# A change to a kernel

A Trainium2 kernel in Tile for eight cores. Each change is traced through the code before it is run; then its result is given, and at the end why.

## The inputs

From the reference program:

~~~python
D_MODEL = 1024
BATCH = 1
SEQ = 2048
DEPTH = 1
D_MIX = D_MODEL
D_MLSTM = D_MIX // 2
D_CONV = D_MIX - D_MLSTM
N_MLSTM_HEADS = 4
HEAD_DIM = D_MLSTM // N_MLSTM_HEADS
N_CONV_GROUPS = 4
CONV_GROUP_DIM = D_CONV // N_CONV_GROUPS
CONV_WIDTH = 31
QK_CONV_WIDTH = 4
CHUNK = 128
D_FF = 4 * D_MODEL
EPS = 1e-6
D_IN_PROJ = 4 * D_MLSTM + 2 * N_MLSTM_HEADS + 2 * D_CONV
kernel_name = "hybrid_mlstm_conformerconv_sqrelu_sandwich"
_drawn_inputs = setup_float32
def setup_float32(seed: int = 0) -> dict:
    key = jax.random.key(0)
    ks = jax.random.split(key, 20)
    f32 = jnp.float32
    def gain(k, shape):
        return (1.0 + 0.1 * jax.random.normal(k, shape)).astype(f32)
    def dense(k, shape, fan_in):
        return (jax.random.normal(k, shape) * fan_in ** -0.5).astype(f32)
    f_bias = jnp.linspace(3.0, 6.0, N_MLSTM_HEADS)[None, :] + 0.1 * jax.random.normal(ks[4], (DEPTH, N_MLSTM_HEADS))
    i_bias = 0.1 * jax.random.normal(ks[5], (DEPTH, N_MLSTM_HEADS))
    return {
        "x": jax.random.normal(ks[0], (BATCH, SEQ, D_MODEL), f32),
        "pre_mix_norm_w": gain(ks[1], (DEPTH, D_MODEL)),
        "w_in": dense(ks[2], (DEPTH, D_MODEL, D_IN_PROJ), D_MODEL),
        "qk_conv_w": dense(ks[3], (DEPTH, QK_CONV_WIDTH, 2 * D_MLSTM), QK_CONV_WIDTH),
        "qk_conv_b": (0.02 * jax.random.normal(ks[6], (DEPTH, 2 * D_MLSTM))).astype(f32),
        "gate_bias": jnp.concatenate([i_bias, f_bias], axis=-1).astype(f32),
        "mlstm_norm_w": gain(ks[7], (DEPTH, D_MLSTM)),
        "conv_w": dense(ks[8], (DEPTH, CONV_WIDTH, D_CONV), CONV_WIDTH),
        "conv_b": (0.02 * jax.random.normal(ks[9], (DEPTH, D_CONV))).astype(f32),
        "conv_norm_w": gain(ks[10], (DEPTH, D_CONV)),
        "conv_norm_b": (0.02 * jax.random.normal(ks[11], (DEPTH, D_CONV))).astype(f32),
        "w_out": dense(ks[12], (DEPTH, D_MIX, D_MODEL), D_MIX),
        "post_mix_norm_w": gain(ks[13], (DEPTH, D_MODEL)),
        "pre_mlp_norm_w": gain(ks[14], (DEPTH, D_MODEL)),
        "w_ff1": dense(ks[15], (DEPTH, D_MODEL, D_FF), D_MODEL),
        "w_ff2": dense(ks[16], (DEPTH, D_FF, D_MODEL), D_FF),
        "post_mlp_norm_w": gain(ks[17], (DEPTH, D_MODEL)),
    }
def setup_float32(seed=0):
    import zlib
    import numpy as np
    out = dict(_drawn_inputs(seed))
    spreads = {}
    factors = {'qk_conv_b': 4.72, 'conv_norm_b': 4.86}
    for name, (base, spread) in spreads.items():
        noise = np.random.default_rng([zlib.crc32(name.encode()), seed]).standard_normal(out[name].shape)
        drawn = base * np.exp(spread * noise) if base else spread * noise
        out[name] = __import__('jax').numpy.asarray(drawn.astype(out[name].dtype))
    for name, factor in factors.items():
        out[name] = (out[name] * factor).astype(out[name].dtype)
    return out
def setup_inputs():
    return {k: jnp.asarray(v).astype(jnp.bfloat16) for k, v in setup_float32(0).items()}
~~~

## The kernel

This version passes the check below. Parts that the changes do not touch are left out, as marked.

~~~python
import math
import numpy as np
import concourse.bass as bass
from concourse import mybir
from concourse.expressions import smax
from concourse.libnrt import PhysicalAddress
from concourse.replica_groups import get_dma_mask_from_physical, logical_to_physical_core_id
BF = mybir.dt.bfloat16
F32 = mybir.dt.float32
A = mybir.AluOpType
AF = mybir.ActivationFunctionType
ET = mybir.EngineType
EPS = 1e-6
GROUPS = [list(range(8))]
LNS = math.log(0.25 * 128.0 ** -0.5)
def input_shard_spec():
    return {}
def _bf16_table():
    t = np.zeros((128, 864), np.float32)
    t[:, 0:128] = np.eye(128)
    s = np.arange(128)
    t[:, 224:352] = np.where(s[:, None] > s[None, :], -1e30, 0.0)
    for h in range(4):
        for k in (h, 32 + h, 64 + h):
            t[k, 352 + 128 * h:352 + 128 * (h + 1)] = 1.0
    t[:, 128:192] = (s[:, None] % 64 == np.arange(64)[None, :])
    t[:, 192:224] = (s[:, None] % 32 == np.arange(32)[None, :])
    return t
def _rank_table():
    t = np.zeros((8, 128, 48), np.float32)
    for r in range(8):
        t[r, :, 0] = 1.0 if r > 0 else 0.0
        t[r, :, 8:16] = (np.arange(8) < r)[None, :]
        t[r, :, 16:24] = np.where(np.arange(8) < r, 0.0, -1e30)[None, :]
        for q in range(3):
            for h in range(4):
                t[r, 32 * q + h, 32 + 4 * q + h] = 1.0
        t[r, :, 24:28] = (np.arange(128)[:, None] == np.arange(4)[None, :])
    return t.reshape(8 * 128, 48)
def kernel(tc, ins, outs):
    nc = tc.nc
    out = outs[0]
    V, S, P, T = nc.vector, nc.scalar, nc.gpsimd, nc.tensor
# ... lines 44 to 46 left out
    w_in = ins["w_in"][0].rearrange("(k p) e -> p k e", p=128)
    w_out = ins["w_out"][0].rearrange("(k p) e -> p k e", p=128)
# ... lines 49 to 57 left out
    ):
        sb = tc.alloc_tile_pool(name="act1", bufs=1)
        def mm(name, shape=(128, 512)):
            return pmm.tile(list(shape), F32, tag="mm", name=name)
        warm = cst.tile([128, 8], F32, name="warm")
        V.memset(warm[:], 0.0)
        S.activation(warm[:, 0:1], warm[:, 1:2], AF.Softplus)
        wz = wk.tile([128, 512], BF, tag="jk", bufs=2, name="wz")
        V.memset(wz[:], 0.0)
        cw = cst.tile([32, 512], BF, name="cw")
        V.memset(cw[:], 0.0)
        halfc = cst.tile([128, 8], F32, name="halfc")
        V.memset(halfc[:], -0.5)
        pid = nc.sync.partition_id()
        xt = [sb.tile([128, 1024], BF, name=f"x{j}") for j in range(2)]
        xh = sb.tile([32, 1024], BF, name="xh")
# ... lines 74 to 76 left out
        rt = cst.tile([128, 48], F32, name="rt")
        nc.sync.dma_start(out=rt[:], in_=rt_d[bass.ds(pid * 128, 128), :])
        bi = cst.tile([128, 224], BF, name="bi")
        P.dma_start(out=bi[:], in_=bt_d[:, 0:224])
        ident, eye2, eye32 = bi[:, 0:128], bi[:, 128:192], bi[:, 192:224]
        def vec(nm):
            src = ins[nm][0]
            return src.rearrange("t (k p) -> (t k) p", p=128) if nm == "qk_conv_w" else src.rearrange("(k p) -> k p", p=128)
        vra = cst.tile([48, 128], BF, name="vra")
        vrb = cst.tile([24, 128], BF, name="vrb")
        for nm, o, n in (("pre_mix_norm_w", 0, 8), ("qk_conv_b", 8, 8), ("qk_conv_w", 16, 32)):
            P.dma_start(out=vra[o:o + n, :], in_=vec(nm))
        P.dma_start(out=cw[0:31, :], in_=ins["conv_w"][0])
        wg = cst.tile([128, 8, 8], BF, name="wg")
        nc.sync.dma_start(out=wg[:], in_=w_in[:, :, 2048:2056])
        def wload(src):
            t = wts.tile([128, 8, 512] if src.shape[1] == 8 else [128, 4, 1024], BF, tag="w", name="w")
            nc.sync.dma_start(out=t[:], in_=src)
            return t
        w_k = wload(w_in[:, :, 512:1024])
        gb = cst.tile([4, 2], BF, name="gb")
        nc.sync.dma_start(out=gb[:], in_=ins["gate_bias"][0].rearrange("(g h) -> h g", g=2))
        bt = cst.tile([128, 640], BF, name="bt")
        nc.sync.dma_start(out=bt[:], in_=bt_d[:, 224:864])
        maskneg = bt[:, 0:128]
        def sel(h):
            return bt[:, 128 + 128 * h:256 + 128 * h]
        w_v = wload(w_in[:, :, 1024:1536])
        for nm, o, n in (("mlstm_norm_w", 0, 4), ("conv_norm_w", 4, 4), ("conv_norm_b", 8, 4), ("pre_mlp_norm_w", 12, 8), ("conv_b", 20, 4)):
            nc.sync.dma_start(out=vrb[o:o + n, :], in_=vec(nm))
        w_q = wload(w_in[:, :, 0:512])
        w_ga = wload(w_in[:, :, 2568:3080])
        w_va = wload(w_in[:, :, 2056:2568])
        w_o = wload(w_in[:, :, 1536:2048])
        def pw_half(out_, in_, n=1):
            P.tensor_tensor(out_, in_, halfc[0:in_.shape[0], 0:n], A.pow)
        pwm = mm("pwm")
        for _ in range(10):
            T.matmul(pwm[:], wz[:, 0:128], wz[:], start=True, stop=True)
        hA = sb.tile([128, 5, 290], BF, name="hA")
        hB = sb.tile([128, 3, 290], BF, name="hB")
        def hT(k, a, b):
            return hA[:, k, a:b] if k < 5 else hB[:, k - 5, a:b]
        vt = cst.tile([128, 48], F32, name="vt")
        vt2 = cst.tile([128, 24], F32, name="vt2")
# ... lines 122 to 126 left out
        def pn_sq(i):
            t, p, _ = xs[i]
            ss = wk.tile([128, 2], F32, tag="ss", bufs=3, name="ss")
            jk = wk.tile([128, 512], BF, tag="jk", bufs=2, name="jk")
            jk2 = wk.tile([128, 512], BF, tag="jk2", bufs=1, name="jk2")
            S.activation(jk[0:p, :], t[:, 0:512], AF.Square, scale=1.0 / 32, accum_out=ss[0:p, 0:1])
            V.scalar_tensor_tensor(jk2[0:p, :], t[:, 512:1024], 1.0 / 1024, t[:, 512:1024], A.mult, A.mult, accum_out=ss[0:p, 1:2])
            ms = wk.tile([128, 2], F32, tag="ms", bufs=3, name="ms")
# ... lines 135 to 139 left out
        def pn_x(i):
            t, p, _ = xs[i]
            xq = wk.tile([128, 1024], BF, tag="xn", name="xq")
            V.tensor_scalar(xq[0:p, :], t[:], msq[i][0:p, 1:2], None, A.mult)
            xqs.append(xq)
        def pn_t(i):
            _, p, _ = xs[i]
            tp = ptp.tile([128, 5, 128], BF, tag="tp", name="tp")
            tq = pmm.tile([128, 3, 128], BF, tag="mm", name="tq")
            for k in range(8):
                dst = tp[:, k, 0:p] if k < 5 else tq[:, k - 5, 0:p]
                T.transpose(dst, xqs[i][0:p, 128 * k:128 * (k + 1)], bi[0:p, 0:p])
            tps.append((tp, tq))
        def pn_e(i):
            _, p, off = xs[i]
            for k in range(5, 8):
                S.activation(hB[:, k - 5, off:off + p], tps[i][1][:, k - 5, 0:p], AF.Copy, scale=pmw[:, k:k + 1])
            V.tensor_tensor(hA[:, :, off:off + p], tps[i][0][:, :, 0:p], pmw[:, 0:5].unsqueeze(2).to_broadcast([128, 5, p]), A.mult)
        pn_sq(0)
        pn_sq(1)
        pv = ptp.tile([128, 1024], BF, tag="tp", name="pv")
# ... lines 161 to 174 left out
        w2c = cst.tile([128, 16, 8], BF, name="w2c")
        S.activation(w2c[:], pw[:], AF.Copy, scale=0.5)
        WD = cst.tile([128, 16, 8, 32], BF, name="WD")
        def wd(g):
            P.tensor_tensor(WD[:, 4 * g:4 * g + 4].rearrange("p a b c -> p (a b) c"), eye32.unsqueeze(1).to_broadcast([128, 32, 32]),
                            w2c[:, 4 * g:4 * g + 4].rearrange("p a b -> p (a b)").unsqueeze(2).to_broadcast([128, 32, 32]), A.mult)
        I4 = rt[0:4, 24:28]
        S12 = rt[0:68, 32:44]
        gbf = cst.tile([4, 2], F32, name="gbf")
        gbn = cst.tile([4, 1], F32, name="gbn")
        zer = sb.tile([4, 256], F32, name="zer")
        P.memset(zer[:], 0.0)
        P.tensor_copy(gbf[:], gb[:])
        P.tensor_scalar(gbn[:], gbf[:, 1:2], -1.0, None, A.mult)
        pay = sb.tile([128, 4, 130], BF, name="pay")
        P.memset(pay[:], 0.0)
        R = sb.tile([128, 256], BF, name="R")
        P.memset(R[:], 0.0)
        va = sb.tile([128, 2, 4, 130], BF, name="va")
        P.memset(va[:, :, :, 128:130], 1.0)
        u = sb.tile([128, 4, 290], BF, name="u")
        P.memset(u[:, :, 288:290], 0.0)
        US = sb.tile([128, 16, 266], BF, name="US")
        ones4 = cst.tile([4, 128], F32, name="ones4")
        P.memset(ones4[:], 1.0)
        lns = cst.tile([128, 1], F32, name="lns")
        P.memset(lns[:], LNS)
        def row(name, n=256):
            return sb.tile([4, n], F32, name=name)
        pgi, pgf = mm("pgi", (4, 256)), mm("pgf", (4, 256))
        for c in range(2):
            for (pg, c0) in ((pgf, 4), (pgi, 0)):
# ... lines 207 to 211 left out
        stk = sb.tile([68, 256], F32, name="stk")
        P.memset(stk[:], 0.0)
        stk2 = sb.tile([68, 256], F32, name="stk2")
        P.memset(stk2[:], 0.0)
        aa, wrow = stk[0:4, :], stk[32:36, :]
        S.activation(sp[:], pgf[:], AF.Softplus, scale=-1.0, bias=gbn[:])
        V.tensor_tensor_scan(nb[:], sp[:], zer[:], 0.0, A.add, A.add)
        V.scalar_tensor_tensor(aa, pgi[:], gbf[:, 0:1], nb[:], A.add, A.add)
        V.tensor_tensor_scan(mm_[:], aa, aa, -1e30, A.max, A.max)
        sw = row("sw")
        V.tensor_scalar(sw[:], aa, mm_[:, 255:256], None, A.subtract)
        S.activation(wrow, sw[:], AF.Exp)
        gpay = sb.tile([4, 2], F32, name="gpay")
        P.tensor_tensor(gpay[:, 0:1], mm_[:, 255:256], nb[:, 255:256], A.subtract)
        P.tensor_scalar(gpay[:, 1:2], nb[:, 255:256], -1.0, None, A.mult)
        gev = sb.tile([4, 8, 2], F32, name="gev")
        every = sb.tile([128, 8, 520], BF, name="every")
        r1, r2 = row("r1"), row("r2")
        hi, mi = sb.tile([4, 256], BF, name="hi"), sb.tile([4, 256], BF, name="mi")
        P.tensor_scalar(hi[:], mm_[:], -1.0, None, A.mult)
        P.tensor_copy(R[0:4, :], hi[:])
        P.tensor_tensor(r1[:], mm_[:], hi[:], A.add)
        P.tensor_scalar(mi[:], r1[:], -1.0, None, A.mult)
        P.tensor_copy(R[32:36, :], mi[:])
        P.tensor_tensor(r2[:], r1[:], mi[:], A.add)
        P.tensor_scalar(R[64:68, :], r2[:], -1.0, None, A.mult)
        def qk_mm(w, h, ch):
            ps = mm("pqk")
            for k in range(8):
                T.matmul(ps[:, 0:259], w[:, k, 128 * h:128 * (h + 1)], hT(k, 29, 288), start=(k == 0), stop=(k == 7))
            z = wk.tile([128, 256], F32, tag="z", bufs=4, name="z")
            S.activation(z[:], ps[:, 0:256], AF.Identity, scale=qcw[:, ch:ch + 1], bias=qcb[:, ch:ch + 1])
            return ps, z
        def qk_tap(ps, z, ch, j):
            V.scalar_tensor_tensor(z[:], ps[:, j:j + 256], qcw[:, 8 * j + ch:8 * j + ch + 1], z[:], A.mult, A.add)
        def qk_act(z, dst):
            tq = wk.tile([128, 256], F32, tag="tq", name="tq")
            S.activation(tq[:], z[:], AF.Tanh, scale=0.5)
            V.scalar_tensor_tensor(dst, tq[:], 1.0, z[:], A.add, A.mult)
        def q_tile(h):
            ps, z = qk_mm(w_q, h, h)
            for j in range(1, 4):
                qk_tap(ps, z, h, j)
            qk_act(z, qT[:, h, :])
        kT = sb.tile([128, 4, 256], BF, name="kT")
        qT = sb.tile([128, 4, 256], BF, name="qT")
        for hp in range(2):
            pz = [qk_mm(w_k, 2 * hp + i, 4 + 2 * hp + i) for i in range(2)]
            for j in range(1, 4):
                for i in range(2):
                    qk_tap(*pz[i], 4 + 2 * hp + i, j)
            for i in range(2):
                qk_act(pz[i][1], kT[:, 2 * hp + i, :])
        wd(0)
        for c in range(2):
            ps = mm("pv_")
            for k in range(8):
                T.matmul(ps[:], hT(k, 32 + 128 * c, 160 + 128 * c), w_v[:, k, :], start=(k == 0), stop=(k == 7))
            S.copy(va[:, c, :, 0:128], ps[:].rearrange("p (h e) -> p h e", h=4))
        pc = mm("pc")
        for c in range(2):
            T.matmul(pc[:, 8 * c:8 * c + 8], stk[0:36, 128 * c:128 * c + 128], S12[0:36, 0:8], start=True, stop=True)
        pv2 = ptp.tile([128, 1024], BF, tag="tp", name="pv2")
        T.transpose(pv2[:, 0:24], vrb[:], bi[0:24, 0:24])
        acol = sb.tile([128, 2, 8], F32, name="acol")
        V.tensor_copy(acol[:].rearrange("p a b -> p (a b)"), pc[:, 0:16])
        S.copy(vt2[:], pv2[:, 0:24])
        def vg(g):
            pga, pva = mm("pga"), mm("pva")
            for (ps, w) in ((pga, w_ga), (pva, w_va)):
                for k in range(8):
                    T.matmul(ps[:, 0:288], w[:, k, 128 * g:128 * (g + 1)], hT(k, 0, 288), start=(k == 0), stop=(k == 7))
            th = wk.tile([128, 288], BF, tag="th", name="th")
            S.activation(th[:], pga[:, 0:288], AF.Tanh, scale=0.5)
            V.scalar_tensor_tensor(u[:, g, 0:288], th[:], 1.0, pva[:, 0:288], A.add, A.mult)
        uD = nc.dram_tensor("u_shift", [2, 256, 290], BF)
        def shift(g):
            d = uD[g // 2]
            nc.sync.dma_start(out=d.rearrange("(g p) t -> p g t", p=128), in_=u[:, g:g + 2, :])
            for s in range(4):
                nc.sync.dma_start(out=US[32 * s:32 * s + 32, 4 * g:4 * g + 8, :], in_=d.rearrange("(k p) t -> p k t", p=32)[:, :, 8 * s:8 * s + 266])
        EE = []
        for h in range(4):
            pe = mm("pe")
            T.matmul(pe[:, 0:256], sel(h), R[:, 0:256], start=True, stop=False)
            T.matmul(pe[:, 0:128], ident, maskneg, start=False, stop=True)
            T.matmul(pe[:, 256:384], sel(h), R[:, 128:256], start=True, stop=False)
            T.matmul(pe[:, 256:384], ident, maskneg, start=False, stop=True)
            E = sb.tile([128, 384], BF, name=f"E{h}")
            S.activation(E[:, 0:256], pe[:, 0:256], AF.Exp, bias=acol[:, 0, h:h + 1])
            S.activation(E[:, 256:384], pe[:, 256:384], AF.Exp, bias=acol[:, 1, h:h + 1])
            EE.append(E)
        vg(0)
        kw = sb.tile([128, 2, 4, 128], BF, name="kw")
        for c in range(2):
            tp = ptp.tile([128, 8, 128], BF, tag="tp", name="tpk")
            for h in range(4):
                T.transpose(tp[:, h, :], kT[:, h, 128 * c:128 * c + 128], ident)
            V.tensor_tensor(kw[:, c, :, :], tp[:, 0:4, :], acol[:, c, 4:8].unsqueeze(2).to_broadcast([128, 4, 128]), A.mult)
        q_tile(0)
        for hp in range(2):
            ps = mm("pst")
            for h2 in range(2):
                h = 2 * hp + h2
                for c in range(2):
                    T.matmul(ps[:, 129 * h2:129 * h2 + 129], kw[:, c, h, :], va[:, c, h, 0:129], start=(c == 0), stop=(c == 1))
            S.copy(pay[:, 2 * hp:2 * hp + 2, 0:129], ps[:, 0:258].rearrange("p (h e) -> p h e", h=2))
        with tc.collective(replica_groups=GROUPS, shared_outs=[gev[:], every[:]], sems=2) as cc:
            i0 = cc.remote_dma_broadcast_einops(gev[:], gpay[:], remote_sem=cc.sems[0], repeat="R p f -> S p R f")
            i1 = cc.remote_dma_broadcast_einops(every[:], pay[:].rearrange("p h e -> p (h e)"), remote_sem=cc.sems[1], repeat="R p f -> S p R f")
            cc.wait_inc(cc.sems[0], i0, acquire=[gev[:]])
            wd(1)
            cc.wait_inc(cc.sems[1], i1, acquire=[every[:]])
        wd(2)
        wd(3)
        vg(1)
        shift(0)
        pre, wl, suml, msk = (sb.tile([4, 8], F32, name=n) for n in ("pre", "wl", "suml", "msk"))
        Bv, Mv = gev[:, :, 1], gev[:, :, 0]
        z8 = cst.tile([4, 8], F32, name="z8")
        V.memset(z8[:], 0.0)
        V.tensor_tensor_scan(pre[:], Bv, z8[:], 0.0, A.add, A.add)
        V.tensor_tensor(msk[:], Bv, rt[0:4, 8:16], A.mult)
        pr = sb.tile([4, 2], F32, name="pr")
        V.tensor_reduce(pr[:, 0:1], msk[:], mybir.AxisListType.X, A.add)
        V.tensor_tensor(wl[:], Mv, pre[:], A.subtract)
        V.scalar_tensor_tensor(wl[:], wl[:], pr[:, 0:1], rt[0:4, 16:24], A.add, A.add)
        V.tensor_reduce(pr[:, 1:2], wl[:], mybir.AxisListType.X, A.max)
        V.tensor_tensor(pr[:, 1:2], pr[:, 1:2], pr[:, 0:1], A.max)
        wexp = sb.tile([4, 8], F32, name="wexp")
        V.tensor_scalar(suml[:], wl[:], pr[:, 1:2], None, A.subtract)
        S.activation(wexp[:], suml[:], AF.Exp)
        wdg = sb.tile([4, 8, 4], F32, name="wdg")
        V.tensor_tensor(wdg[:], wexp[:].unsqueeze(2).to_broadcast([4, 8, 4]), I4.unsqueeze(1).to_broadcast([4, 8, 4]), A.mult)
        q_tile(1)
        pwc = mm("pwc", (128, 32))
        T.matmul(pwc[:], ones4[:], wdg[:].rearrange("p a b -> p (a b)"), start=True, stop=True)
        wcol = sb.tile([128, 32], F32, name="wcol")
        V.tensor_copy(wcol[:], pwc[:])
        mt = row("mt")
        al, be, em = stk2[0:4, :], stk2[32:36, :], stk2[64:68, :]
        t1, t2, t3 = r1, r2, sw
        P.tensor_scalar(mt[:], mm_[:], pr[:, 1:2], None, A.max)
        P.tensor_tensor(t1[:], mm_[:], mt[:], A.subtract)
        P.tensor_scalar(t3[:], mt[:], pr[:, 1:2], None, A.subtract)
        P.tensor_tensor(t2[:], nb[:], mt[:], A.subtract)
        P.tensor_scalar(t2[:], t2[:], 80.0, None, A.min)
        vg(2)
        q_tile(2)
        for h in range(4):
            for r in range(7):
                o = i = every[:, r, 130 * h:130 * h + 130]
                wc = wcol[:, 4 * r + h:4 * r + h + 1]
                if h == 3 or (h == 1 and r % 2):
                    S.activation(o, i, AF.Copy, scale=wc)
                else:
                    V.tensor_scalar(o, i, wc, None, A.mult)
        vg(3)
        shift(2)
        q_tile(3)
        Cin = sb.tile([128, 4, 130], BF, name="Cin")
        for hp in range(2):
            pci = mm("pci")
            for r in range(7):
                T.matmul(pci[:, 0:260], ident, every[:, r, 260 * hp:260 * hp + 260], start=(r == 0), stop=(r == 6))
            V.tensor_copy(Cin[:, 2 * hp:2 * hp + 2, :].rearrange("p b e -> p (b e)"), pci[:, 0:260])
        S.activation(al, t1[:], AF.Exp, bias=lns[0:4, :])
        S.activation(be, t3[:], AF.Exp, scale=-1.0, bias=lns[0:4, :])
        S.activation(em, t2[:], AF.Exp)
        S.activation(warm[:, 2:3], warm[:, 1:2], AF.Silu)
        gate_t = cst.tile([1, 8], BF, name="gate_t")
        nc.sync.dma_start(out=gate_t[:], in_=every[0:1, 7, 0:8])
        w_ou = [wload(w_out[:, :, 512 * i:512 * (i + 1)]) for i in range(2)]
        xr = cst.tile([128, 4, 512], BF, name="xr")
        wpost = cst.tile([128, 512], BF, name="wpost")
        wpost2 = cst.tile([128, 512], BF, name="wpost2")
        for h in range(2):
            nc.sync.dma_start(out=xr[64 * h:64 * h + 64, :, :], in_=x[0, bass.ds(pid * 256, 256), 512 * h:512 * h + 512].rearrange("(t p) f -> p t f", p=64))
            nc.sync.dma_start(out=wpost[64 * h:64 * h + 64, :], in_=ins["post_mix_norm_w"][0:1, 512 * h:512 * h + 512].to_broadcast([64, 512]))
            nc.sync.dma_start(out=wpost2[64 * h:64 * h + 64, :], in_=ins["post_mlp_norm_w"][0:1, 512 * h:512 * h + 512].to_broadcast([64, 512]))
        w_1 = [wload(w1v[:, :, 512 * i:512 * (i + 1)]) for i in range(8)]
        w_2 = [wload(w2v[:, 4 * i:4 * i + 4, :]) for i in range(8)]
        EP = []
        for h in range(4):
            ps = mm("psc")
            T.matmul(ps[:, 0:256], kT[:, h, 0:128], qT[:, h, :], start=True, stop=True)
            T.matmul(ps[:, 256:384], kT[:, h, 128:256], qT[:, h, 128:256], start=True, stop=True)
            V.tensor_tensor(EE[h][:], ps[:, 0:384], EE[h][:], A.mult)
            EP.append(EE[h])
        pc2 = mm("pc2")
        for c in range(2):
            T.matmul(pc2[:, 12 * c:12 * c + 12], stk2[:, 128 * c:128 * c + 128], S12[:], start=True, stop=True)
        abe = sb.tile([128, 32], F32, name="abe")
        V.tensor_copy(abe[:, 0:24], pc2[:, 0:24])
        def abc(c, i, h=0, n=1):
            return abe[:, 12 * c + 4 * i + h:12 * c + 4 * i + h + n]
        tho = sb.tile([128, 2, 512], BF, name="tho")
        def ogate(c):
            ps = mm("po")
            for k in range(8):
                T.matmul(ps[:], hT(k, 32 + 128 * c, 160 + 128 * c), w_o[:, k, :], start=(k == 0), stop=(k == 7))
            S.activation(tho[:, c, :], ps[:], AF.Tanh, scale=0.5)
        cvb = sb.tile([128, 4, 256], BF, name="cvb")
        def dconv(g):
            ps = mm("pcv", (128, 256))
            for j in range(8):
                for b in range(4):
                    T.matmul(ps[32 * b:32 * b + 32, :], WD[:, 4 * g + b, j, :], US[:, 4 * g + b, 2 + j:258 + j], start=(j == 0), stop=(j == 7), tile_position=(0, 32 * b))
            S.activation(cvb[:, g, :], ps[:], AF.Identity, bias=cbv[:, g:g + 1])
        def cvtr(c, tp):
            for g in range(4):
                T.transpose(tp[:, 4 * c + g, :], cvb[:, g, 128 * c:128 * c + 128], ident)
        yT = cst.tile([128, 8, 256], BF, name="yT")
        def conv_stats(ps):
            st = wk.tile([128, 4, 6], F32, tag="cst_", name="st")
            mv = wk.tile([128, 4, 2], F32, tag="cmv_", name="mv")
            for g in range(4):
                V.bn_stats(st[:, g, :], ps[:, g, :])
            for g in range(4):
                V.bn_aggr(mv[:, g, :], st[:, g, :])
            rs = wk.tile([128, 12], F32, tag="rs", name="rs")
            V.tensor_scalar(rs[:, 0:4], mv[:, :, 1], EPS, None, A.add)
            pw_half(rs[:, 4:8], rs[:, 0:4], 4)
            return ps, mv, rs
        def conv_apply(ps, mv, rs):
            V.scalar_tensor_tensor(rs[:, 8:12], mv[:, :, 0], -1.0, rs[:, 4:8], A.mult, A.mult)
            zc = wk.tile([128, 512], BF, tag="zc", name="zc")
            for g in range(4):
                S.activation(zc[:, 128 * g:128 * g + 128], ps[:, g, :], AF.Identity, scale=rs[:, 4 + g:5 + g], bias=rs[:, 8 + g:9 + g])
            return zc
        def conv_out(c, zc):
            tp = ptp.tile([128, 8, 128], BF, tag="tp", name="tpc")
            for g in range(4):
                T.transpose(tp[:, g, :], zc[:, 128 * g:128 * g + 128], ident)
            for g in range(4):
                S.activation(yT[:, 4 + g, 128 * c:128 * c + 128], tp[:, g, :], AF.Silu, bias=cnb[:, g:g + 1], scale=cnw[:, g:g + 1])
        num = sb.tile([128, 2, 4, 130], F32, name="num")
        for h in range(4):
            pin, pit = mm("pin", (128, 2, 130)), mm("pit", (128, 2, 130))
            T.matmul(pit[:, 0, 0:129], EP[h][:, 0:128], va[:, 0, h, 0:129], start=True, stop=True)
            T.matmul(pit[:, 1, 0:129], EP[h][:, 128:256], va[:, 0, h, 0:129], start=True, stop=False)
            T.matmul(pit[:, 1, 0:129], EP[h][:, 256:384], va[:, 1, h, 0:129], start=False, stop=True)
            for c in range(2):
                T.matmul(pin[:, c, 0:129], qT[:, h, 128 * c:128 * c + 128], Cin[:, h, 0:129], start=True, stop=True)
            for c in range(2):
                tmp = wk.tile([128, 130], F32, tag="tmp", bufs=4, name="tmp")
                S.activation(tmp[:, 0:129], pin[:, c, 0:129], AF.Copy, scale=abc(c, 1, h))
                V.scalar_tensor_tensor(num[:, c, h, 0:129], pit[:, c, 0:129], abc(c, 0, h), tmp[:, 0:129], A.mult, A.add)
        def head_stats(c):
            st = wk.tile([128, 4, 6], F32, tag="cst_", name="st2")
            mv = wk.tile([128, 4, 2], F32, tag="cmv_", name="mv2")
            for h in range(4):
                V.bn_stats(st[:, h, :], num[:, c, h, 0:128])
            dn = wk.tile([128, 4], F32, tag="dn", name="dn")
            V.scalar_tensor_tensor(dn[:], num[:, c, :, 128], -1.0, num[:, c, :, 128], A.mult, A.max)
            for h in range(4):
                V.bn_aggr(mv[:, h, :], st[:, h, :])
            V.tensor_tensor(dn[:], dn[:], abc(c, 2, 0, 4), A.max)
            V.reciprocal(dn[:], dn[:])
            v2 = wk.tile([128, 16], F32, tag="vr2", name="v2")
            V.tensor_tensor(v2[:, 0:4], dn[:], dn[:], A.mult)
            V.tensor_tensor(v2[:, 0:4], v2[:, 0:4], mv[:, :, 1], A.mult)
            V.tensor_scalar(v2[:, 0:4], v2[:, 0:4], EPS, None, A.add)
            pw_half(v2[:, 4:8], v2[:, 0:4], 4)
            return mv, dn, v2
        def head_apply(c, mv, dn, v2):
            V.tensor_tensor(v2[:, 8:12], v2[:, 4:8], dn[:], A.mult)
            V.scalar_tensor_tensor(v2[:, 12:16], mv[:, :, 0], -1.0, v2[:, 8:12], A.mult, A.mult)
            hn = wk.tile([128, 512], BF, tag="hn", name="hn")
            for h in range(4):
                if h % 2:
                    V.tensor_scalar(hn[:, 128 * h:128 * h + 128], num[:, c, h, 0:128], v2[:, 8 + h:9 + h], v2[:, 12 + h:13 + h], A.mult, A.add)
                else:
                    S.activation(hn[:, 128 * h:128 * h + 128], num[:, c, h, 0:128], AF.Identity, scale=v2[:, 8 + h:9 + h], bias=v2[:, 12 + h:13 + h])
            return hn
        def head_gate(c, hn):
            ym = wk.tile([128, 512], BF, tag="ym", bufs=1, name="ym")
            V.scalar_tensor_tensor(ym[:], tho[:, c, :], 1.0, hn[:], A.add, A.mult)
            return ym
        def head_out(c, ym):
            tp = ptp.tile([128, 8, 128], BF, tag="tp", name="tpy")
            for h in range(4):
                T.transpose(tp[:, h, :], ym[:, 128 * h:128 * h + 128], ident)
            V.scalar_tensor_tensor(yT[:, 0:4, 128 * c:128 * c + 128], tp[:, 0:4, :], 0.5, mlw.unsqueeze(2).to_broadcast([128, 4, 128]), A.mult, A.mult)
        x1 = [cst.tile([128, 512], BF, name=f"x1_{t}") for t in range(4)]
        h2T = cst.tile([128, 8, 256], BF, name="h2T")
        pairm = cst.tile([128, 2, 64], F32, name="pairm")
        P.tensor_copy(pairm[:], eye2.unsqueeze(1).to_broadcast([128, 2, 64]))
        ssx = cst.tile([128, 4], F32, name="ssx")
        def pair_sum(ss, n=1):
            pp = ptp.tile([128, 512], F32, tag="tp", name="pp")
            T.matmul(pp[:, 0:n], pairm[:].rearrange("p a b -> p (a b)"), ss, start=True, stop=True)
            return pp[:, 0:n]
        def wout_mm(t, ps, ks):
            for k in ks:
                for i in range(2):
                    T.matmul(ps[64 * i:64 * i + 64, :], yT[:, k, 64 * t:64 * t + 64], w_ou[i][:, k, :], start=(k == 0), stop=(k == 7), tile_position=(0, 64 * i))
        def post_a(ps):
            ss = wk.tile([128, 1], F32, tag="ssp", bufs=3, name="ssp")
            jk = wk.tile([128, 512], BF, tag="jk", bufs=2, name="jkp")
            S.activation(jk[:], ps[:], AF.Square, scale=1.0 / 32, accum_out=ss[:])
            return ss
        def wout_post(t, ps, ss):
            pp = pair_sum(ss[:])
            ms = wk.tile([128, 2], F32, tag="ms", bufs=3, name="msp")
            V.tensor_scalar(ms[:, 0:1], pp, EPS, None, A.add)
            pw_half(ms[:, 1:2], ms[:, 0:1])
            tt = wk.tile([128, 512], BF, tag="tt", name="tt")
            V.scalar_tensor_tensor(tt[:], ps[:], ms[:, 1:2], wpost[:], A.mult, A.mult)
            V.tensor_tensor(x1[t][:], tt[:], xr[:, t, :], A.add)
            jk = wk.tile([128, 512], BF, tag="jk", bufs=2, name="jkx")
            S.activation(jk[:], x1[t][:], AF.Square, scale=1.0 / 32, accum_out=ssx[:, t:t + 1])
        def wout_tr(t):
            tp = ptp.tile([128, 4, 2, 64], BF, tag="tp", name="tp2")
            for k in range(4):
                T.transpose(tp[:, k].rearrange("p a b -> p (a b)"), x1[t][:, 128 * k:128 * (k + 1)], ident)
            V.tensor_tensor(h2T[:, :, 64 * t:64 * t + 64].rearrange("p (h k) t -> p h k t", h=2), tp[:].rearrange("p k h t -> p h k t"),
                            pmlp.rearrange("p (h k) -> p h k", h=2).unsqueeze(3).to_broadcast([128, 2, 4, 64]), A.mult)
        ogate(0)
        hs0 = head_stats(0)
        hs1 = head_stats(1)
        for g in range(4):
            dconv(g)
        hn0 = head_apply(0, *hs0)
        ym0 = head_gate(0, hn0)
        ptv = ptp.tile([128, 8, 128], BF, tag="tp", name="ptv")
        cvtr(0, ptv)
        cvtr(1, ptv)
        ptv0, ptv1 = ptv[:, 0:4, :], ptv[:, 4:8, :]
        cs0 = conv_stats(ptv0)
        head_out(0, ym0)
        ogate(1)
        zc0 = conv_apply(*cs0)
        hn1 = head_apply(1, *hs1)
        cs1 = conv_stats(ptv1)
        po = [mm("pwo") for _ in range(2)]
        so = [None] * 4
        wout_mm(0, po[0], range(4))
        conv_out(0, zc0)
        wout_mm(1, po[1], range(4))
        ym1 = head_gate(1, hn1)
        zc1 = conv_apply(*cs1)
        head_out(1, ym1)
        wout_mm(0, po[0], range(4, 8))
        so[0] = post_a(po[0])
        wout_mm(1, po[1], range(4, 8))
        so[1] = post_a(po[1])
        conv_out(1, zc1)
        po += [mm("pwo") for _ in range(2)]
        wout_mm(2, po[2], range(4))
        wout_post(0, po[0], so[0])
        wout_mm(3, po[3], range(4))
        wout_post(1, po[1], so[1])
        wout_mm(2, po[2], range(4, 8))
        so[2] = post_a(po[2])
        wout_mm(3, po[3], range(4, 8))
        so[3] = post_a(po[3])
        wout_tr(0)
        wout_post(2, po[2], so[2])
        wout_tr(1)
        sb.release()
        sb = tc.alloc_tile_pool(name="act2", bufs=1, reuse_waits="tile")
        a2T = sb.tile([128, 32, 256], BF, name="a2T")
        def ff1(f, c0, n):
            ps = mm("pf")
            for k in range(8):
                T.matmul(ps[:, 0:n], w_1[f // 4][:, k, 128 * (f % 4):128 * (f % 4) + 128], h2T[:, k, c0:c0 + n], start=(k == 0), stop=(k == 7))
            rl = wk.tile([128, 256], BF, tag="rl", bufs=3, name="rl")
            S.activation(rl[:, 0:n], ps[:, 0:n], AF.Relu)
            V.tensor_tensor(a2T[:, f, c0:c0 + n], rl[:, 0:n], rl[:, 0:n], A.mult)
# ... lines 582 to 591 left out
        r2 = cst.tile([128, 4], F32, name="r2sq")
        r4 = cst.tile([128, 4], F32, name="r4")
# ... lines 594 to 600 left out
        land = sb.tile([128, 4, 8, 512], BF, name="land")
        fins = [sb.tile([128, 512], BF, name=f"fin{t}") for t in range(4)]
        def ff2_mm(t, ps, fs):
            for f in fs:
                for i in range(2):
                    T.matmul(ps[64 * i:64 * i + 64, :], a2T[:, f, 64 * t:64 * t + 64], w_2[f // 4][:, f % 4, 512 * i:512 * i + 512], start=(f == 0), stop=(f == 31), tile_position=(0, 64 * i))
        def ff2_post(t, ps, ss):
            pp = pair_sum(ss[:])
            q = wk.tile([128, 8], F32, tag="nq", name="nq")
# ... lines 610 to 618 left out
            tt = wk.tile([128, 512], BF, tag="tt", name="tt2")
# ... lines 620 to 631 left out
        with tc.collective(replica_groups=GROUPS, shared_outs=[land[:]], sems=4) as cc:
            for arm in tc.SwitchCoreId([ET.Pool], n=128):
# ... lines 634 to 641 left out
                else:
                    cc.wait_entry_barrier(synchronizes=[land[:]])
                    tot = 0
                    for rr in range(1, 8):
                        p2 = logical_to_physical_core_id(base + rr, arm.node_id_4, trn_type="TRN2")
                        tot += bin(get_dma_mask_from_physical(p2, pd)).count("1")
                    for t in range(4):
                        for h in range(2):
                            P.dma_start(out=ov[h, t, :, 0, :], in_=fins[t][64 * h:64 * h + 64, :])
                        cc.wait_inc(cc.sems[t], tot, acquire=[land[:, t]])
                        for h in range(2):
                            P.dma_start(out=ov[h, t, :, 1:8, :], in_=land[64 * h:64 * h + 64, t, 1:8, :])
        sb.release()
def _np_bf16(a):
    import ml_dtypes
    return a.astype(ml_dtypes.bfloat16)
~~~

## The check

Each version is built for the chip and then run in the instruction-level simulator with its race detector on. The run must end, and the outputs must be finite and agree with the reference within bounds. A version can fail by a data race, a semaphore race, a deadlock, NaN or inf, wrong values, a read of memory that it has not written, or a refusal by the build. The simulator fills memory that was never written with NaN and refuses most reads of bytes that still belong to an earlier tile. Tile gives a tile its slot at its first write; tiles of one tag take their slots in the order in which the code first writes them, while other ready work may be reordered; a deadlock over slots is found when the kernel is built.

## Change 1, to the kernel above

~~~diff
--- before.py
+++ after.py
@@ -12,7 +12,7 @@
 ET = mybir.EngineType
 EPS = 1e-6
 GROUPS = [list(range(8))]
-LNS = math.log(0.25 * 128.0 ** -0.5)
+LNS = -0.5 * math.log(128.0)
 def input_shard_spec():
     return {}
 def _bf16_table():
@@ -106,8 +106,6 @@
             nc.sync.dma_start(out=vrb[o:o + n, :], in_=vec(nm))
         w_q = wload(w_in[:, :, 0:512])
         w_ga = wload(w_in[:, :, 2568:3080])
-        w_va = wload(w_in[:, :, 2056:2568])
-        w_o = wload(w_in[:, :, 1536:2048])
         def pw_half(out_, in_, n=1):
             P.tensor_tensor(out_, in_, halfc[0:in_.shape[0], 0:n], A.pow)
         pwm = mm("pwm")
@@ -197,6 +195,8 @@
         US = sb.tile([128, 16, 266], BF, name="US")
         ones4 = cst.tile([4, 128], F32, name="ones4")
         P.memset(ones4[:], 1.0)
+        ecs = cst.tile([4, 8], F32, name="ecs")
+        P.memset(ecs[:], math.e)
         lns = cst.tile([128, 1], F32, name="lns")
         P.memset(lns[:], LNS)
         def row(name, n=256):
@@ -220,12 +220,14 @@
         V.tensor_tensor_scan(mm_[:], aa, aa, -1e30, A.max, A.max)
         sw = row("sw")
         V.tensor_scalar(sw[:], aa, mm_[:, 255:256], None, A.subtract)
-        S.activation(wrow, sw[:], AF.Exp)
         gpay = sb.tile([4, 2], F32, name="gpay")
         P.tensor_tensor(gpay[:, 0:1], mm_[:, 255:256], nb[:, 255:256], A.subtract)
         P.tensor_scalar(gpay[:, 1:2], nb[:, 255:256], -1.0, None, A.mult)
         gev = sb.tile([4, 8, 2], F32, name="gev")
         every = sb.tile([128, 8, 520], BF, name="every")
+        cc_cm = tc.collective(replica_groups=GROUPS, shared_outs=[gev[:], every[:]], sems=2)
+        cc = cc_cm.__enter__()
+        i0 = cc.remote_dma_broadcast_einops(gev[:], gpay[:], remote_sem=cc.sems[0], repeat="R p f -> S p R f")
         r1, r2 = row("r1"), row("r2")
         hi, mi = sb.tile([4, 256], BF, name="hi"), sb.tile([4, 256], BF, name="mi")
         P.tensor_scalar(hi[:], mm_[:], -1.0, None, A.mult)
@@ -235,6 +237,11 @@
         P.tensor_copy(R[32:36, :], mi[:])
         P.tensor_tensor(r2[:], r1[:], mi[:], A.add)
         P.tensor_scalar(R[64:68, :], r2[:], -1.0, None, A.mult)
+        gate_1 = cst.tile([1, 8], BF, name="gate_1")
+        nc.sync.dma_start(out=gate_1[:], in_=hi[0:1, 0:8])
+        w_va = wload(w_in[:, :, 2056:2568])
+        w_o = wload(w_in[:, :, 1536:2048])
+        cc.wait_inc(cc.sems[0], i0, acquire=[gev[:]])
         def qk_mm(w, h, ch):
             ps = mm("pqk")
             for k in range(8):
@@ -244,29 +251,30 @@
             return ps, z
         def qk_tap(ps, z, ch, j):
             V.scalar_tensor_tensor(z[:], ps[:, j:j + 256], qcw[:, 8 * j + ch:8 * j + ch + 1], z[:], A.mult, A.add)
-        def qk_act(z, dst):
-            tq = wk.tile([128, 256], F32, tag="tq", name="tq")
-            S.activation(tq[:], z[:], AF.Tanh, scale=0.5)
-            V.scalar_tensor_tensor(dst, tq[:], 1.0, z[:], A.add, A.mult)
         def q_tile(h):
             ps, z = qk_mm(w_q, h, h)
             for j in range(1, 4):
                 qk_tap(ps, z, h, j)
-            qk_act(z, qT[:, h, :])
+            S.activation(qT[:, h, :], z[:], AF.Silu)
         kT = sb.tile([128, 4, 256], BF, name="kT")
         qT = sb.tile([128, 4, 256], BF, name="qT")
+        zk = []
         for hp in range(2):
             pz = [qk_mm(w_k, 2 * hp + i, 4 + 2 * hp + i) for i in range(2)]
+            if hp == 0:
+                S.activation(wrow, sw[:], AF.Exp)
             for j in range(1, 4):
                 for i in range(2):
                     qk_tap(*pz[i], 4 + 2 * hp + i, j)
-            for i in range(2):
-                qk_act(pz[i][1], kT[:, 2 * hp + i, :])
+            zk += pz
         wd(0)
         for c in range(2):
             ps = mm("pv_")
             for k in range(8):
                 T.matmul(ps[:], hT(k, 32 + 128 * c, 160 + 128 * c), w_v[:, k, :], start=(k == 0), stop=(k == 7))
+            if c == 0:
+                for h in range(4):
+                    S.activation(kT[:, h, :], zk[h][1][:], AF.Silu)
             S.copy(va[:, c, :, 0:128], ps[:].rearrange("p (h e) -> p h e", h=4))
         pc = mm("pc")
         for c in range(2):
@@ -290,42 +298,12 @@
             nc.sync.dma_start(out=d.rearrange("(g p) t -> p g t", p=128), in_=u[:, g:g + 2, :])
             for s in range(4):
                 nc.sync.dma_start(out=US[32 * s:32 * s + 32, 4 * g:4 * g + 8, :], in_=d.rearrange("(k p) t -> p k t", p=32)[:, :, 8 * s:8 * s + 266])
-        EE = []
-        for h in range(4):
-            pe = mm("pe")
-            T.matmul(pe[:, 0:256], sel(h), R[:, 0:256], start=True, stop=False)
-            T.matmul(pe[:, 0:128], ident, maskneg, start=False, stop=True)
-            T.matmul(pe[:, 256:384], sel(h), R[:, 128:256], start=True, stop=False)
-            T.matmul(pe[:, 256:384], ident, maskneg, start=False, stop=True)
-            E = sb.tile([128, 384], BF, name=f"E{h}")
-            S.activation(E[:, 0:256], pe[:, 0:256], AF.Exp, bias=acol[:, 0, h:h + 1])
-            S.activation(E[:, 256:384], pe[:, 256:384], AF.Exp, bias=acol[:, 1, h:h + 1])
-            EE.append(E)
-        vg(0)
         kw = sb.tile([128, 2, 4, 128], BF, name="kw")
         for c in range(2):
             tp = ptp.tile([128, 8, 128], BF, tag="tp", name="tpk")
             for h in range(4):
                 T.transpose(tp[:, h, :], kT[:, h, 128 * c:128 * c + 128], ident)
             V.tensor_tensor(kw[:, c, :, :], tp[:, 0:4, :], acol[:, c, 4:8].unsqueeze(2).to_broadcast([128, 4, 128]), A.mult)
-        q_tile(0)
-        for hp in range(2):
-            ps = mm("pst")
-            for h2 in range(2):
-                h = 2 * hp + h2
-                for c in range(2):
-                    T.matmul(ps[:, 129 * h2:129 * h2 + 129], kw[:, c, h, :], va[:, c, h, 0:129], start=(c == 0), stop=(c == 1))
-            S.copy(pay[:, 2 * hp:2 * hp + 2, 0:129], ps[:, 0:258].rearrange("p (h e) -> p h e", h=2))
-        with tc.collective(replica_groups=GROUPS, shared_outs=[gev[:], every[:]], sems=2) as cc:
-            i0 = cc.remote_dma_broadcast_einops(gev[:], gpay[:], remote_sem=cc.sems[0], repeat="R p f -> S p R f")
-            i1 = cc.remote_dma_broadcast_einops(every[:], pay[:].rearrange("p h e -> p (h e)"), remote_sem=cc.sems[1], repeat="R p f -> S p R f")
-            cc.wait_inc(cc.sems[0], i0, acquire=[gev[:]])
-            wd(1)
-            cc.wait_inc(cc.sems[1], i1, acquire=[every[:]])
-        wd(2)
-        wd(3)
-        vg(1)
-        shift(0)
         pre, wl, suml, msk = (sb.tile([4, 8], F32, name=n) for n in ("pre", "wl", "suml", "msk"))
         Bv, Mv = gev[:, :, 1], gev[:, :, 0]
         z8 = cst.tile([4, 8], F32, name="z8")
@@ -340,14 +318,24 @@
         V.tensor_tensor(pr[:, 1:2], pr[:, 1:2], pr[:, 0:1], A.max)
         wexp = sb.tile([4, 8], F32, name="wexp")
         V.tensor_scalar(suml[:], wl[:], pr[:, 1:2], None, A.subtract)
-        S.activation(wexp[:], suml[:], AF.Exp)
+        P.tensor_tensor(wexp[:], ecs[:], suml[:], A.pow)
         wdg = sb.tile([4, 8, 4], F32, name="wdg")
-        V.tensor_tensor(wdg[:], wexp[:].unsqueeze(2).to_broadcast([4, 8, 4]), I4.unsqueeze(1).to_broadcast([4, 8, 4]), A.mult)
+        P.tensor_tensor(wdg[:], wexp[:].unsqueeze(2).to_broadcast([4, 8, 4]), I4.unsqueeze(1).to_broadcast([4, 8, 4]), A.mult)
+        q_tile(0)
+        for hp in range(2):
+            ps = mm("pst")
+            for h2 in range(2):
+                h = 2 * hp + h2
+                for c in range(2):
+                    T.matmul(ps[:, 129 * h2:129 * h2 + 129], kw[:, c, h, :], va[:, c, h, 0:129], start=(c == 0), stop=(c == 1))
+            S.copy(pay[:, 2 * hp:2 * hp + 2, 0:129], ps[:, 0:258].rearrange("p (h e) -> p h e", h=2))
+        i1 = cc.remote_dma_broadcast_einops(every[:], pay[:].rearrange("p h e -> p (h e)"), remote_sem=cc.sems[1], repeat="R p f -> S p R f")
         q_tile(1)
+        q_tile(2)
         pwc = mm("pwc", (128, 32))
         T.matmul(pwc[:], ones4[:], wdg[:].rearrange("p a b -> p (a b)"), start=True, stop=True)
         wcol = sb.tile([128, 32], F32, name="wcol")
-        V.tensor_copy(wcol[:], pwc[:])
+        S.copy(wcol[:], pwc[:])
         mt = row("mt")
         al, be, em = stk2[0:4, :], stk2[32:36, :], stk2[64:68, :]
         t1, t2, t3 = r1, r2, sw
@@ -356,32 +344,44 @@
         P.tensor_scalar(t3[:], mt[:], pr[:, 1:2], None, A.subtract)
         P.tensor_tensor(t2[:], nb[:], mt[:], A.subtract)
         P.tensor_scalar(t2[:], t2[:], 80.0, None, A.min)
-        vg(2)
-        q_tile(2)
+        dgt = wts.tile([128, 8, 512], BF, tag="w", name="dgt")
+        dg = dgt[:].rearrange("p a (b c) -> p (a b) c", c=128)
+        def diag(h):
+            P.tensor_tensor(dg[:, 7 * h:7 * h + 7, :], ident.unsqueeze(1).to_broadcast([128, 7, 128]),
+                            wcol[:].rearrange("p (r h) -> p r h", h=4)[:, 0:7, h].unsqueeze(2).to_broadcast([128, 7, 128]), A.mult)
+        q_tile(3)
+        diag(0)
+        diag(1)
+        cc.wait_inc(cc.sems[1], i1, acquire=[every[:]])
+        cc_cm.__exit__(None, None, None)
+        diag(2)
+        diag(3)
+        for g in range(1, 4):
+            wd(g)
+        vg(0)
+        vg(1)
+        gate_t = cst.tile([1, 8], BF, name="gate_t")
+        nc.sync.dma_start(out=gate_t[:], in_=every[0:1, 7, 0:8])
+        w_ou = [wload(w_out[:, :, 0:512])]
+        shift(0)
+        w_ou.append(wload(w_out[:, :, 512:1024]))
+        EE = []
         for h in range(4):
-            for r in range(7):
-                o = i = every[:, r, 130 * h:130 * h + 130]
-                wc = wcol[:, 4 * r + h:4 * r + h + 1]
-                if h == 3 or (h == 1 and r % 2):
-                    S.activation(o, i, AF.Copy, scale=wc)
-                else:
-                    V.tensor_scalar(o, i, wc, None, A.mult)
-        vg(3)
-        shift(2)
-        q_tile(3)
-        Cin = sb.tile([128, 4, 130], BF, name="Cin")
-        for hp in range(2):
-            pci = mm("pci")
-            for r in range(7):
-                T.matmul(pci[:, 0:260], ident, every[:, r, 260 * hp:260 * hp + 260], start=(r == 0), stop=(r == 6))
-            V.tensor_copy(Cin[:, 2 * hp:2 * hp + 2, :].rearrange("p b e -> p (b e)"), pci[:, 0:260])
+            pe = mm("pe")
+            T.matmul(pe[:, 0:256], sel(h), R[:, 0:256], start=True, stop=False)
+            T.matmul(pe[:, 0:128], ident, maskneg, start=False, stop=True)
+            T.matmul(pe[:, 256:384], sel(h), R[:, 128:256], start=True, stop=False)
+            T.matmul(pe[:, 256:384], ident, maskneg, start=False, stop=True)
+            E = sb.tile([128, 384], BF, name=f"E{h}")
+            S.activation(E[:, 0:256], pe[:, 0:256], AF.Exp, bias=acol[:, 0, h:h + 1])
+            S.activation(E[:, 256:384], pe[:, 256:384], AF.Exp, bias=acol[:, 1, h:h + 1])
+            EE.append(E)
         S.activation(al, t1[:], AF.Exp, bias=lns[0:4, :])
         S.activation(be, t3[:], AF.Exp, scale=-1.0, bias=lns[0:4, :])
         S.activation(em, t2[:], AF.Exp)
-        S.activation(warm[:, 2:3], warm[:, 1:2], AF.Silu)
-        gate_t = cst.tile([1, 8], BF, name="gate_t")
-        nc.sync.dma_start(out=gate_t[:], in_=every[0:1, 7, 0:8])
-        w_ou = [wload(w_out[:, :, 512 * i:512 * (i + 1)]) for i in range(2)]
+        vg(2)
+        vg(3)
+        shift(2)
         xr = cst.tile([128, 4, 512], BF, name="xr")
         wpost = cst.tile([128, 512], BF, name="wpost")
         wpost2 = cst.tile([128, 512], BF, name="wpost2")
@@ -398,6 +398,13 @@
             T.matmul(ps[:, 256:384], kT[:, h, 128:256], qT[:, h, 128:256], start=True, stop=True)
             V.tensor_tensor(EE[h][:], ps[:, 0:384], EE[h][:], A.mult)
             EP.append(EE[h])
+        Cin = sb.tile([128, 4, 130], BF, name="Cin")
+        for hp in range(2):
+            pci = mm("pci")
+            for h in (2 * hp, 2 * hp + 1):
+                for r in range(7):
+                    T.matmul(pci[:, 130 * (h - 2 * hp):130 * (h - 2 * hp) + 130], dg[:, 7 * h + r, :], every[:, r, 130 * h:130 * h + 130], start=(r == 0), stop=(r == 6))
+            V.tensor_copy(Cin[:, 2 * hp:2 * hp + 2, :].rearrange("p b e -> p (b e)"), pci[:, 0:260])
         pc2 = mm("pc2")
         for c in range(2):
             T.matmul(pc2[:, 12 * c:12 * c + 12], stk2[:, 128 * c:128 * c + 128], S12[:], start=True, stop=True)
@@ -406,9 +413,11 @@
         def abc(c, i, h=0, n=1):
             return abe[:, 12 * c + 4 * i + h:12 * c + 4 * i + h + n]
         tho = sb.tile([128, 2, 512], BF, name="tho")
-        def ogate(c):
+        def ogate(c, hook=None):
             ps = mm("po")
             for k in range(8):
+                if hook:
+                    hook(k)
                 T.matmul(ps[:], hT(k, 32 + 128 * c, 160 + 128 * c), w_o[:, k, :], start=(k == 0), stop=(k == 7))
             S.activation(tho[:, c, :], ps[:], AF.Tanh, scale=0.5)
         cvb = sb.tile([128, 4, 256], BF, name="cvb")
@@ -527,33 +536,36 @@
                 T.transpose(tp[:, k].rearrange("p a b -> p (a b)"), x1[t][:, 128 * k:128 * (k + 1)], ident)
             V.tensor_tensor(h2T[:, :, 64 * t:64 * t + 64].rearrange("p (h k) t -> p h k t", h=2), tp[:].rearrange("p k h t -> p h k t"),
                             pmlp.rearrange("p (h k) -> p h k", h=2).unsqueeze(3).to_broadcast([128, 2, 4, 64]), A.mult)
-        ogate(0)
+        S.activation(warm[:, 2:3], warm[:, 1:2], AF.Silu)
         hs0 = head_stats(0)
         hs1 = head_stats(1)
         for g in range(4):
             dconv(g)
+        ptv = ptp.tile([128, 8, 128], BF, tag="tp", name="ptv")
+        ptv0, ptv1 = ptv[:, 0:4, :], ptv[:, 4:8, :]
+        def mid_o(k):
+            if k == 2:
+                cvtr(0, ptv)
+                cvtr(1, ptv)
         hn0 = head_apply(0, *hs0)
+        ogate(0, mid_o)
+        cs0 = conv_stats(ptv0)
         ym0 = head_gate(0, hn0)
-        ptv = ptp.tile([128, 8, 128], BF, tag="tp", name="ptv")
-        cvtr(0, ptv)
-        cvtr(1, ptv)
-        ptv0, ptv1 = ptv[:, 0:4, :], ptv[:, 4:8, :]
-        cs0 = conv_stats(ptv0)
+        cs1 = conv_stats(ptv1)
+        hn1 = head_apply(1, *hs1)
+        zc0 = conv_apply(*cs0)
+        ogate(1)
         head_out(0, ym0)
-        ogate(1)
-        zc0 = conv_apply(*cs0)
-        hn1 = head_apply(1, *hs1)
-        cs1 = conv_stats(ptv1)
         po = [mm("pwo") for _ in range(2)]
         so = [None] * 4
         wout_mm(0, po[0], range(4))
         conv_out(0, zc0)
-        wout_mm(1, po[1], range(4))
         ym1 = head_gate(1, hn1)
         zc1 = conv_apply(*cs1)
-        head_out(1, ym1)
+        wout_mm(1, po[1], range(4))
         wout_mm(0, po[0], range(4, 8))
         so[0] = post_a(po[0])
+        head_out(1, ym1)
         wout_mm(1, po[1], range(4, 8))
         so[1] = post_a(po[1])
         conv_out(1, zc1)
~~~

### Trace

1. Hunks in order.
- `LNS` changes from ln(0.25·128^-0.5) to -0.5·ln 128.
- `w_va` and `w_o` leave the early load list (tag "w", pool `wts`).
- New `ecs` [4,8] F32 filled with e.
- `wrow` Exp is delayed. The collective is opened by hand, with broadcast `i0` sent at once.
- New `gate_1` DMA reads `hi`, then `w_va` and `w_o` load, then the wait on `cc.sems[0]`.
- `qk_act` is removed; Silu writes `qT` and `kT` directly, with `kT` delayed through `zk`.
- The EE block, `vg(0)`, `q_tile(0)`, the pay block and the old collective move.
- `wexp` becomes a Pool pow, `wdg` a Pool multiply, and `wcol` a Scalar copy.
- In-place scaling of `every` is replaced by diagonal matrices `dgt` (tag "w") and a changed `Cin` matmul.
- `w_ou`, `gate_t`, `shift`, `wd` and `vg` are reordered; `ogate` gains a hook.
- The tail is reordered around `ptv`, `cs0`, `cs1` and the heads.

2. Does the scale still agree? Before, `tq[:]` was tanh(z/2) and `(tq+1)*z` is 2·silu(z), so a q·k product carried 4 and `LNS` carried 0.25. Now each is silu(z) once, and `LNS` has no 0.25. Both routes, `psc` (q times k) and `Cin` (k through `kw`, then q through `pin`), carry one q and one k, and `al` and `be` both add `lns`. `em` never had it. The values match.

3. Do the held `z` tiles fit? Tag "z" has `bufs=4`. Trip hp=0 makes z0 and z1, hp=1 makes z2 and z3, and all four live until `S.activation(kT[:, h, :], zk[h][1][:], AF.Silu)`. The next is `q_tile(0)`, a fifth tile that comes after those reads in code. `zk += pz` puts h=0..3 in order, and index 1 is `z`. The Silu lines depend only on the taps, so nothing circular arises. The `ps` part of the tuple is only a Python reference; its last access is a tap.

4. Is `wrow` written before it is read? The Exp goes out in trip hp=0; the `pc` matmul on `stk[0:36, ...]` follows. `stk` is memset earlier. `sw`, the input, is rewritten only as `t3`, later in code, a tracked write-after-read.

5. Collective. `i0` reads `gpay`, written just above it by Pool. Each core sends `i0` before `cc.wait_inc(cc.sems[0], i0, ...)`, so no core waits for something that a peer sends only after its own wait. `i1` reads `pay`, written by memset and by the two `S.copy` calls before it; its wait is on `sems[1]`, a different semaphore. Before that wait stand `diag(0)` and `diag(1)`, which need `wcol`, from `pwc`, `wdg`, `wexp` and `gev`: nothing from `every`. `gev` is first read as `Bv`, after its acquire; `every` is first read by `gate_t` and the `Cin` matmuls, after its acquire and the exit. The old block already held an ordinary `wd(1)` inside the context. How the builder treats a longer open context is not visible here, and the verdict does not rest on it.

6. Sync queue. `gate_1` [1,8] BF reads `hi[0:1, 0:8]`, BF, written by Pool. `hi` comes from the gates through `wg`, needing neither `w_va` nor `w_o`. Those two are first read in `vg(0)` and `ogate(0)`, after their loads. `gate_t` waits on `every`, which needs peers' `pay`: `w_k`, `w_v`, already loaded. `shift(0)` needs `u` groups 0 and 1, from `vg(0)` and `vg(1)`, both printed before it; `shift(2)` follows `vg(2)` and `vg(3)`.

7. Can tag "w" close a cycle? The `bufs` of `wts` is left out. First-write order is w_k, w_v, w_q, w_ga, w_va, w_o, dgt, w_ou0, w_ou1, w_1 ×8, w_2 ×8. With six slots as an example, dgt takes w_k's, freed by the k matmuls; w_ou0 takes w_v's; w_ou1 takes w_q's, freed by `q_tile(3)`, which precedes. Then w_1[0..1] need `vg(3)`, w_1[2] needs the `Cin` matmuls, w_1[3] needs `ogate(1)`. None of those users needs a DMA queued behind the w_1 loads: `US`, `xr`, `wpost` and `w_ou` all come before. More slots only loosen this.

8. Is `wexp` right? `P.tensor_tensor(wexp[:], ecs[:], suml[:], A.pow)` is e to the power `suml`. `suml` is at most 0 because `pr[:,1:2]` is at least the maximum of `wl`; masked entries near -1e30 give 0, not NaN. Operands are F32 in SBUF, legal for Pool, and `pw_half` uses the same operation. `ecs` is memset well before.

9. `diag(h)`: the out is `dg[:, 7h:7h+7, :]`; h=0 writes 0..6, h=3 writes 21..27, inside 32. The scale is `wcol` viewed "p (r h)", column 4r+h; `pwc` column 4a+b sums `wdg[k,a,b]` = wexp[b,a], so column 4r+h is the weight of rank r, head h. The matmul with `dg[:, 7*h+r, :]` as stationary gives the diagonal times `every[:, r, 130h:130h+130]`. For hp=1, h=3 the columns are 130..259. The first head's group ends before the second one's `start` clears the bank's bits, which by the Trainium skill's PSUM page leaves data alone. All 260 columns are written before the copy. The weight is rounded to bf16 where formerly the product was; the error is of like size. Blocks 28..31 are never read. `S.copy(wcol[:], pwc[:])` is a legal Scalar read of PSUM.

10. EE block moved: it reads `R`, `acol`, `bt`, all complete earlier. The first reader of `EE[h]` is the `psc` loop, still after it. `kw` reads `acol[:, c, 4:8]`, copied from `pc` before.

11. Tail. `mid_o(2)` puts eight transposes into `ptv` amid `po`'s accumulation; `ptv` is another pool's bank, so `po`'s bits are untouched. `cvb` is complete after the four `dconv`. `ym0` reads `tho[:, 0]` after `ogate(0)`; `ym1` reads `tho[:, 1]` after `ogate(1)`.

12. Tag "cmv_": order hs0, hs1, cs0, cs1. If the default is two slots, cs0 takes hs0's after `head_apply(0)`, and cs1 waits for `head_apply(1)` or `conv_apply(*cs0)`, both printed after cs1. Is this a cycle? `head_apply(1)` reads `num`, `mv2`, `dn`, `v2` and writes `hn1`, whose predecessor is freed by `ym0`. None depends on cs1, so that ready work may be placed first. It is a delay, not a cycle. `conv_apply(*cs0)` is free likewise.

13. Tag "tp": ptv, tpy0, tpc0, tpy1. `ptv` lives until `zc1`; with two slots tpc0 uses the one that `head_out(0)` frees, and `zc1` depends on no later "tp" tile. `ym` with `bufs=1`: ym0 is freed by `head_out(0)`, before ym1. Closed.

14. Space: `ecs` and `gate_1` add some tens of bytes; the `tq` tag (1 KiB per slot) disappears; `dgt` shares an existing slot size. The total cannot be formed, but it does not grow.

15. No fault found. The riskiest access is the read of `every` by the `Cin` matmuls, closed by `cc.wait_inc(cc.sems[1], i1, acquire=[every[:]])`; the riskiest ordering is the "cmv_" slot of cs1, closed by `head_apply(1)` being independent of it. The forecast is a pass, with the remaining doubt on slot counts in the lines left out.

Verdict before the run: it passes the check (chance of passing: 80 in 100).

### Result

The version deadlocked.

~~~text
concourse.bass_interp.DeadlockException: Deadlock detected!
Tile mv_1141 (needed by I-1146, InstBNStatsAggregate from kernel.py::440) is waiting for a slot of tag 'cmv_' of pool 'wk' (bufs=2); all of that tag's slots are held by mv2_945, mv_1126.
Tile w_790 (needed by I-791, InstDMACopy from kernel.py::94) is waiting for a slot of tag 'w' (without tag= or offset=, a tile's tag is its name) of pool 'wts' (bufs=10); all of that tag's slots are held by w_674, w_681, w_774, w_776, w_778, w_780, w_782, w_784, w_786, w_788.
If the tiles on a line above must be live at the same time, raise bufs= for their tag or give some of them another tag.
Core 0, ins I-793, InstDMACopy from kernel.py::94 deadlocked waiting for instruction I-791, InstDMACopy from kernel.py::94 to start in instruction I-793
Core 0, ins I-795, InstDMACopy from kernel.py::94 deadlocked waiting for instruction I-793, InstDMACopy from kernel.py::94 to start in instruction I-795
Core 0, ins I-1147, InstBNStatsAggregate from kernel.py::440 deadlocked waiting for instruction I-1146, InstBNStatsAggregate from kernel.py::440 to start in instruction I-1147
Core 0, ins I-1148, InstBNStatsAggregate from kernel.py::440 deadlocked waiting for instruction I-1147, InstBNStatsAggregate from kernel.py::440 to start in instruction I-1148
Core 0, ins I-1149, InstBNStatsAggregate from kernel.py::440 deadlocked waiting for instruction I-1148, InstBNStatsAggregate fr
~~~

## Trying a fix

The message puts `mv_1141` of `cs1` behind two held slots of `cmv_`: `mv2_945` of `hs1` and `mv_1126` of `cs0`. `head_apply(1, *hs1)` and `conv_apply(*cs0)` read them last, each first through a Vector `scalar_tensor_tensor`. The change printed both after `cs1`; before it, `head_apply(1, *hs1)` preceded `cs1`. The Vector stream therefore stops at I-1146, ahead of the instructions that would free a slot; I-1147 and I-1148 queue behind it. The `wts` line follows: `w_790` is `w_2[0]`, and the ten holders are two `w_ou` and eight `w_1`, the former freed only by `wout_mm` work in the stalled tail. The message is cut there. Three such tiles must live together. A separate tag for `conv_stats` supplies this and keeps the new order. `st`, `rs` and `v2` never need a third live tile.

~~~diff
--- before.py
+++ after.py
@@ -434,5 +434,5 @@
         def conv_stats(ps):
             st = wk.tile([128, 4, 6], F32, tag="cst_", name="st")
-            mv = wk.tile([128, 4, 2], F32, tag="cmv_", name="mv")
+            mv = wk.tile([128, 4, 2], F32, tag="cmvc", name="mv")
             for g in range(4):
                 V.bn_stats(st[:, g, :], ps[:, g, :])
~~~

`hs0` and `hs1` fill the two slots of `cmv_`, `cs0` and `cs1` the two of the new tag, so no statistics tile waits for a later reader. The tail can then reach `wout_mm`, which frees `w_ou` for `w_2`. The added space is two slots of 32 bytes per partition, while the `tq` tag of `qk_act` has gone. What remains is a fault in the long collective or in the values that the deadlock hid; the weight favours a pass. Chance of passing: 82 in 100.

The patched version passed the check.

The run confirms that the held statistics tiles were the whole deadlock: with two tags the same order passes, though it was not run on a chip. The message is cut after I-1148, so where the releasing instructions stood in the Vector stream is inferred from the code order. The patch removes the shortage of slots, adds no ordering, and costs only two small slots.

## Why change 1 failed

A slot is free only after its tile's last reader, and where an engine's instructions each wait for the one written before to start, as the message shows here for Vector, reordering does not bring that reader ahead of a waiting write on the same engine. The rule comes from how slots are given at first write, together with the fixed order that the message shows: I-1147 waits for I-1146 to start, and I-1148 for I-1147. Before the change, `conv_apply(*cs0)` and `head_apply(1, *hs1)` both preceded `cs1`, so each slot's last reader was written before the next tile needed it. The change writes both after `cs1`, while the two slots still hold the tiles of `hs1` and `cs0`.

On a chip. The build stops while the instructions are being ordered, so no program exists and nothing reaches a chip.

The trace in hindsight. Step 12 named the very tag, the waiting tile and both releasing calls, then closed the matter with "that ready work may be placed first. It is a delay, not a cycle." It checked data dependence only: `head_apply(1)` indeed reads nothing of cs1. It did not ask which engine frees the slot. Both releasing reads of `mv[:, :, 0]` and the waiting `V.bn_aggr(mv[:, g, :], st[:, g, :])` are Vector instructions, and both releases are written after the wait. Comparing the order with the earlier tail, where `cs1` came after both calls, would have shown what had been given up.

Step 15 repeated the closure. Step 7 worked an example of six slots where the tag has ten; its conclusion that the tag makes no cycle of its own stands, since the patched version leaves that tag alone and passes.

To carry over. When a change reorders calls that share a tag, count the slots at each first write, and find the last reader of the tile whose slot is needed. If that reader is written later on the same engine as the waiting write, or needs work that is, and that engine keeps the written order, as the message shows here for Vector, reordering does not free the slot.
